# A change to a kernel

A Trainium2 kernel in raw Bass. Each change is traced through the code before it is run; then its result is given, and at the end why.

## The inputs

From the reference program:

~~~python
D_MODEL = 1024
BATCH = 1
SEQ = 1024
DEPTH = 1
HEAD_DIM = 64
Q_BLOCK = 128
EPS = 1e-6
A_HEADS = 8
A_W = A_HEADS * HEAD_DIM
B_HEADS = 8
B_W = B_HEADS * HEAD_DIM
B_Q_RANK = 256
B_KV_RANK = 128
IDX_HEADS = 8
IDX_DIM = 32
IDX_TOPK_MAX = 256
C_GROUPS = ((128, 1), (512, 4), (2048, 16))
C_HEADS_PER_GROUP = 4
C_HEADS = C_HEADS_PER_GROUP * len(C_GROUPS)
C_W = C_HEADS * HEAD_DIM
IN_WIDTHS = (A_W, A_W, A_W, A_HEADS, A_W,
             B_Q_RANK, B_KV_RANK, IDX_DIM, IDX_HEADS, B_W,
             C_W, C_W, C_W, C_W,
             D_MODEL, D_MODEL, D_MODEL)
D_IN = sum(IN_WIDTHS)
kernel_name = "hybrid_fox_dsa_dilated_gated"
F32 = jnp.float32
_drawn_inputs = setup_inputs
def setup_inputs(seed: int = 0) -> dict:
    key = jax.random.key(seed)
    ks = jax.random.split(key, 16)
    nrm = lambda k, shape, fan_in: jax.random.normal(k, shape, F32) * (fan_in ** -0.5)
    return {
        "x": jax.random.normal(ks[0], (BATCH, SEQ, D_MODEL), F32),
        "norm_g": 1.0 + 0.05 * jax.random.normal(ks[1], (DEPTH, D_MODEL), F32),
        "w_in": nrm(ks[2], (DEPTH, D_MODEL, D_IN), D_MODEL),
        "b_forget": 1.0 + 0.5 * jax.random.normal(ks[3], (DEPTH, A_HEADS), F32),
        "g_cq": 1.0 + 0.05 * jax.random.normal(ks[4], (DEPTH, B_Q_RANK), F32),
        "w_uq": nrm(ks[5], (DEPTH, B_Q_RANK, B_W), B_Q_RANK),
        "w_uq_idx": nrm(ks[6], (DEPTH, B_Q_RANK, IDX_HEADS * IDX_DIM), B_Q_RANK),
        "g_ckv": 1.0 + 0.05 * jax.random.normal(ks[7], (DEPTH, B_KV_RANK), F32),
        "w_ukv": nrm(ks[8], (DEPTH, B_KV_RANK, 2 * HEAD_DIM), B_KV_RANK),
        "w_a": nrm(ks[9], (DEPTH, A_W, D_MODEL), A_W),
        "w_b": nrm(ks[10], (DEPTH, B_W, D_MODEL), B_W),
        "w_c": nrm(ks[11], (DEPTH, C_W, D_MODEL), C_W),
        "w_o": nrm(ks[12], (DEPTH, D_MODEL, D_MODEL), D_MODEL),
        "final_g": 1.0 + 0.05 * jax.random.normal(ks[13], (D_MODEL,), F32),
    }
def setup_inputs(seed=0):
    import zlib
    import numpy as np
    out = dict(_drawn_inputs(seed))
    spreads = {}
    factors = {'g_ckv': 6.884}
    for name, (base, spread) in spreads.items():
        noise = np.random.default_rng([zlib.crc32(name.encode()), seed]).standard_normal(out[name].shape)
        drawn = base * np.exp(spread * noise) if base else spread * noise
        out[name] = __import__('jax').numpy.asarray(drawn.astype(out[name].dtype))
    for name, factor in factors.items():
        out[name] = (out[name] * factor).astype(out[name].dtype)
    return out
~~~

## The kernel

This version passes the check below. Parts that the changes do not touch are left out, as marked.

~~~python
from contextlib import ExitStack
import numpy as np
import concourse.bass as bass
from concourse import mybir
P = 128
D = 1024
T = 1024
KC = D // P
TB = T // P
HALF = 512
HD = 64
A_HEADS, B_HEADS, C_HEADS, IDX_HEADS = 8, 8, 12, 8
IDX_DIM = 32
# ... lines 14 to 17 left out
SCALE = HD ** -0.5
C_GROUPS = ((128, 1), (512, 4), (2048, 16))
# ... lines 20 to 23 left out
COL, at = {}, 0
# ... lines 25 to 29 left out
ALU = mybir.AluOpType
ACTF = mybir.ActivationFunctionType
# ... lines 32 to 42 stand in the diff
    plan, uses, blocks = [], [0] * 4, []
    count = {"ring": 0, "tp": 0, "hs": 0, "S": 0, "L": 0, "unit": 0, "z": 0, "zt": 0, "qk": 0}
    tiles, unit_of_tp, units_seen = {}, [], []
# ... lines 46 to 51 left out
    def nxt(name, n=1):
        count[name] += n
        return count[name] - n
    def step(kind, **kw):
        plan.append((kind, kw))
        return kw
# ... lines 58 to 65 left out
        for th in range(2):
# ... lines 67 to 70 left out
    def tile_pieces(kind, c, src, chunks=KC, **kw):
        u = [use(0), use(1)]
        tiles[kind, c] = u
        def read(th):
            name = kind[0] if kind[0] in "zgw" else kind
            if name == "z":
                share = ring()
                step("share", br=kw["br"], c=c, th=th, u=share)
                step("z", c=c, u=u, th=th, zn=nxt("z"), zt=nxt("zt"), share=share, **kw)
                if th:
                    split(kw["br"], c)
            elif kind == "ea":
                step("z_early", c=c, u=u, th=th, zt=nxt("zt"))
            else:
                if name in ("qa", "ka"):
                    kw["n"] = nxt("qk")
                step(name, c=c, u=u, th=th, **kw)
        for base in range(0, chunks, 4):
            nk = min(4, chunks - base)
            last = base + nk == chunks
            blocks.append(dict(kind=kind, nk=nk, c=c, base=base, last=last, done=u[1]))
            n = len(blocks) - 1
            for th in range(2):
                step("block", n=n, base=base, nk=nk, u=u[th], th=th, first=base == 0, last=last, src=src)
                if last:
                    later.append(lambda th=th: read(th))
                    if not defer[0]:
                        flush_later()
                yield
    def tile(*args, **kw):
        for _ in tile_pieces(*args, **kw):
            pass
    fill, owed = [], [0.0]
    def pump(pieces):
        owed[0] += pieces
        while owed[0] >= 1 and fill:
            owed[0] -= 1
            flush_later()
            try:
                next(fill[0])
            except StopIteration:
                fill.pop(0)
                owed[0] += 1
        if not fill:
            owed[0] = 0.0
# ... lines 116 to 120 left out
    picking += [(kind, i) for i in range(2, TB) for kind in ("ties", "mask")]
    def pick():
# ... lines 123 to 129 stand in the diff
            for f in before.get(s, []):
# ... lines 131 to 138 stand in the diff
                units[s - 2]["pv"] = ring()
# ... lines 140 to 146 stand in the diff
                    unit_of_tp.append(x)
# ... lines 148 to 160 stand in the diff
        units, before = [], {}
        for ch in range(NCH[br]):
# ... lines 163 to 167 left out
                    tiles["V" + br, ch, half] = ring()
# ... lines 169 to 171 left out
            before.setdefault(at + 1, []).append(v_turns)
            if br == "a":
                for i in range(4):
                    def bcast(h=2 * ch + i % 2, th=i // 2):
# ... lines 176 to 185 stand in the diff
    def share_turns(br):
        for half in range(2):
            step("share_turn", br=br, half=half, use=ring(), hs=nxt("hs"))
    def merge(br):
        n = NCH[br]
        early = EARLY if br == "a" else 0
        for c in range(early, n):
            for piece, _ in enumerate(tile_pieces("z" + br, c, "h", br=br)):
                for done in {0: (0,)}.get(piece, ()) if early and c == early else ():
                    shared(br, done)
# ... lines 196 to 208 stand in the diff
            step("x_turn", kc=kc, th=th, use=use(kc % 4), hs=nxt("hs"))
    step("phase", name="small")
# ... lines 211 to 213 left out
    for name, first, n in (("cq", 0, 2), ("ckv", 2, 1)):
# ... lines 215 to 225 left out
        step(kind, c=c, th=th, u=ring(), hs=nxt("hs"))
        low[kind, c] = count["hs"]
    for th in range(2):
# ... lines 229 to 244 left out
        for half in range(2):
# ... lines 246 to 259 left out
    while picking:
        pick()
    step("phase", name="a")
    attend("a", lambda: [tile_pieces("ea", c, "h") for c in range(EARLY)])
    step("phase", name="b")
# ... lines 265 to 271 stand in the diff
    pump(2)
    share_turns("b")
    flush()
    step("phase", name="o")
    first_wo = len(blocks)
    for half in range(2):
        for cc in range(KC):
            blocks.append(dict(kind="wo", nk=4, c=cc, half=half))
    step("final", first=first_wo, uses=list(uses), S=count["S"])
    return plan, blocks, dict(unit_of_tp=unit_of_tp, units=units_seen, tiles=tiles, first_wo=first_wo)
def hybrid_layer_kernel(nc, x, norm_g, w_in, b_forget, g_cq, w_uq, w_uq_idx, g_ckv, w_ukv, w_a, w_b, w_c, w_o, final_g,
                        out):
    plan, blocks, info = build_plan()
    tiles, units = info["tiles"], info["units"]
    with ExitStack() as ctx:
        def sb(name, shape, dt=F32, es=ctx):
# ... lines 288 to 292 left out
        hs = sb("hs", [P, 2, KC, T], F32R)
        w_raw = sb("w_raw", [P, RAW, 4, P])
        w_hl = sb("w_hl", [P, SPL, 2, 4, P], F32R)
        score = sb("score", [P, P * TB * (TB + 1) // 2])
# ... lines 297 to 299 left out
        tri_b = sb("tri_b", [P, P], BF16)
        c_tables = sb("c_tables", [P, 9 * HD])
        band, pairs = c_tables[:, 0:2 * P], c_tables[:, 2 * P:3 * P]
        stat = c_tables[:, 3 * P:9 * HD].rearrange("p (g b a h) -> p g b a h", g=3, b=TB, a=2)
# ... lines 304 to 307 left out
        den = wnat
        top8 = sb("top8", [P, 8])
        nmax = sb("nmax", [P, 8])
# ... lines 311 to 313 left out
        def at(kib, name, shape, dt=F32):
            with ExitStack() as es:
                if kib:
                    sb(name + "_below", [P, int(kib * 256)], F32, es)
                return sb(name, shape, dt, es)
# ... lines 319 to 331 left out
        Y = {"c": at(0, "yc", [P, 6, T]), "a": at(0, "ya", [P, 4, T]), "b": at(64, "yb", [P, 4, T])}
        Q = {"c": [at(k, f"qc{k}", [P, T]) for k in (24, 36)],
             "a": [at(k, f"qa{k}", [P, 2, T], F32R) for k in (80, 16)]}
        K = {"c": [at(k, f"kc{k}", [P, T]) for k in (28, 40)],
             "a": [at(k, f"ka{k}", [P, 2, T], F32R) for k in (88, 56)]}
# ... lines 337 to 343 stand in the diff
        bits, cand, keep, pos, val, thr, over, above, carry, need = (state[:, i, :] for i in range(10))
        pos, val, thr, over, need = (t.bitcast(F32) for t in (pos, val, thr, over, need))
        bmc = at(62, "bmc", [P, 2, 2 * P])
        negc = [at(k, f"negc{k}", [P, T]) for k in (44, 48, 52, 64)]
        khb, qb, srow = at(80, "khb", [P, 2, T], F32R), at(88, "qb", [P, 2, 2, HALF], F32R), at(76, "srow", [P, T])
# ... lines 349 to 351 left out
        shareC, selC = at(64, "shareC", [ROWS, T], F32R), at(68, "selC", [ROWS, C_HEADS, HD], F32R)
        YH = {"c": at(0, "ych", [P, 6, T], F32R), "a": at(0, "yah", [P, 4, T], F32R), "b": at(64, "ybh", [P, 4, T], F32R)}
        YL = {"c": at(24, "ycl", [P, 6, T], F32R), "a": at(16, "yal", [P, 4, T], F32R), "b": at(0, "ybl", [P, 4, T], F32R)}
# ... lines 355 to 364 stand in the diff
                  bank[2][:], bank[3][:], bank[0][:], bank[1][:]]
        qb_dram = nc.dram_tensor("qb_scratch", [B_HEADS // 2, 2, P, T], F32R, kind="Internal").ap()
        kb_dram = nc.dram_tensor("kb_scratch", [P, 2, T], F32R, kind="Internal").ap()
# ... lines 368 to 370 left out
        x_in = [sem(f"x_in{i}") for i in range(TB)]
# ... lines 372 to 376 left out
        bank_free = [sem(f"bank_free{i}") for i in range(4)]
        slot_full, slot_free, logit_ready = sem("slot_full"), sem("slot_free"), sem("logit_ready")
# ... lines 379 to 392 left out
        z_tanh, z_mul, mixed, early_done = sem("z_tanh"), sem("z_mul"), sem("mixed"), sem("early_done")
        kv_in, qb_in = sem("kv_in"), [sem(f"qb_in{i}") for i in range(2)]
        iq_in = [sem(f"iq_in{i}") for i in range(2)]
        m_high, m_low, o_full, o_free, res_ready = (sem(n) for n in ("m_high", "m_low", "o_full", "o_free", "res_ready"))
# ... lines 397 to 421 left out
        for n, b in enumerate(blocks):
# ... lines 423 to 428 left out
            elif kind == "small":
                src = [(0, cols(w_in[0], COL["fa"], 32)), (32, cols(w_in[0], COL["widx"], 32)),
                       (64, cols(w_in[0], COL["kidx"], 32)), (96, cols(w_in[0], COL["kidx"], 32))]
            elif kind in ("wa", "wb", "wc"):
                src = [(0, cols({"wa": w_a, "wb": w_b, "wc": w_c}[kind][0], c * P))]
            else:
                src = [(0, cols(w_in[0], COL["za" if kind == "ea" else kind] + (c if kind != "ckv" else 0) * P))]
            arrived[n % RAW] += 16 * len(src)
            loads.append((src, arrived[n % RAW]))
        def v_tokens(br, ch, t, b):
            g = ch // 2 if br == "c" else 0
            if g == 1:
                return t.rearrange("q (x r) -> q r x", r=4)[:, b // 2, (b % 2) * P:(b % 2 + 1) * P]
            return t[:, b * P:(b + 1) * P]
# ... lines 443 to 464 stand in the diff
        for kind, a in plan:
            steps.setdefault(kind, []).append(a)
        last_low = {"w" + br: max(z["hs"] for z in steps["z_split"] if z["br"] == br) + 1 for br in "cab"}
        split_of = {(z["br"], z["c"], z["th"]): z["hs"] for z in steps["z_split"]}
        mix_base = {"a": 0, "b": 2 * KC}
        b_low = max(r["hs"] for r in steps["rms_norm"]) + 2
        last_S, last_pv, last_logit = {}, {}, {}
# ... lines 472 to 478 stand in the diff
        shares = {"c": shareC, "a": rowsT, "b": rowsT}
# ... lines 480 to 484 left out
        def _(sp):
# ... lines 486 to 512 left out
            def then(ins):
                chain[0] += 1
                ins.then_inc(pool_consts, 1)
                pool.wait_ge(pool_consts, chain[0])
# ... lines 517 to 619 left out
        def _(pe):
            def split_product(out_, wh, wl, mh, ml, start, stop):
                pe.matmul(out_, wh, mh, start=start, stop=False)
                pe.matmul(out_, wh, ml, start=False, stop=False)
                return pe.matmul(out_, wl, mh, start=False, stop=stop)
            k = 0
            for kind, a in plan:
# ... lines 627 to 723 left out
                elif kind == "c_bcast":
# ... lines 725 to 727 left out
                    claim(pe, u)
# ... lines 729 to 735 stand in the diff
                                freed(pe, u)
# ... lines 737 to 739 left out
                    if last_slot(a) >= 2:
# ... lines 741 to 773 stand in the diff
                        claim(pe, grp["use"])
                        for j, (row, c) in enumerate(grp["parts"]):
# ... lines 776 to 778 left out
                elif kind == "pv":
                    for grp in a["groups"]:
                        freed(pe, grp["use"])
# ... lines 782 to 799 stand in the diff
                    if a["g"] == 0 and a["half"] == 0:
                        pe.wait_ge(slot_free, units_c[-1]["S"] + 1)
# ... lines 802 to 834 left out
                elif kind == "final":
                    pe.wait_ge(slot_free, a["S"])
                    for half in range(2):
# ... lines 838 to 841 left out
                        for cc, tb in order:
                            if half == 0 and tb == 0:
                                pe.wait_ge(m_low, cc + 1)
                                pe.wait_ge(w_low, a["first"] + cc + 1)
                            if half == 0 and cc == 0 and tb >= 4:
                                b = (2, 3, 0, 1)[tb - 4]
                                pe.wait_ge(bank_free[b], a["uses"][b])
                            if half == 1 and cc == 0:
                                pe.wait_ge(o_free, tb + 1)
# ... lines 851 to 858 stand in the diff
        @block.scalar
        def _(act):
# ... lines 861 to 863 left out
            def then(ins):
                chain[0] += 1
                ins.then_inc(act_chain, 1)
                act.wait_ge(act_chain, chain[0])
            def split_high(upto):
                while done[0] < min(upto, len(blocks)):
                    n = done[0]
                    b = blocks[n]
# ... lines 872 to 878 stand in the diff
                            block_done(act, n - SPL)
                        dst, src = w_hl[:, n % SPL, 0, 0:b["nk"], :], w_raw[:, n % RAW, 0:b["nk"], :]
                    A(dst, src, ACTF.Copy).then_inc(w_high, 1)
            k = counted = 0
            for kind, a in plan:
# ... lines 884 to 897 left out
                elif kind == "x_turn":
                    full(act, a["use"])
                    A(hs[:, 0, a["kc"], a["th"] * HALF:(a["th"] + 1) * HALF], bank[a["use"][0]][:], ACTF.Copy,
# ... lines 901 to 907 stand in the diff
                    dst = small[:] if kind == "small" else c_raw[a["c"]][:]
                    A(dst[:, th * HALF:(th + 1) * HALF], bank[th][:], ACTF.Copy).then_inc(bank_free[th], 1)
# ... lines 910 to 985 left out
                        full(act, tiles["V" + br, a["c"] - 1, 1])
# ... lines 987 to 1017 left out
                elif kind == "logits":
                    if a["br"] == "c" and a["b"] == 0:
                        g = a["ch"] // 2
                        if a["ch"]:
                            act.wait_ge(logit_ready, last_logit["c", a["ch"] - 1] + 1)
# ... lines 1023 to 1025 left out
                        for hh in range(2):
                            A(bmc[:, hh, 0:m.shape[1]], m, ACTF.Copy,
                              scale=float(np.float32(c_slope(2 * a["ch"] + hh)) * np.float32(C_GROUPS[g][1]))
                              ).then_inc(bias_ready, 1)
                elif kind == "exp":
# ... lines 1031 to 1039 stand in the diff
                    for grp in a["groups"]:
                        b = grp["use"][0]
                        n = len(grp["parts"])
                        full(act, grp["use"])
                        turned_room(act, grp)
# ... lines 1045 to 1059 stand in the diff
                        W = P * (j + 3)
                        A(idle_out[:, 0:W], score_of(j + 2), ACTF.Sign, bias=cand[:, j:j + 1].bitcast(F32), scale=-1.0,
                          accum_out=val[:, j:j + 1]).then_inc(act_counted, 1)
                        counted += 1
                        act.wait_ge(act_counted, counted)
                elif kind == "stat_turn":
                    full(act, a["use"])
                    g, half = a["g"], a["half"]
                    y, src = statT[:, g, :], bank[a["use"][0]][0:8, :]
# ... lines 1069 to 1095 left out
                elif kind == "z_early":
# ... lines 1097 to 1101 left out
                    A(tm_early[:, th, :], bank[th][:], ACTF.Tanh, scale=0.5).then_inc(z_tanh, 1)
                elif kind == "z_split":
                    th = a["th"]
                    act.wait_ge(z_mul, a["zn"] + 1)
                    A(YH[a["br"]][:, a["c"], th * HALF:(th + 1) * HALF], tm[:, 2 * th + 1, :], ACTF.Copy).then_inc(high_ready, 1)
                elif kind == "g":
                    br, c, th = a["br"], a["c"], a["th"]
                    full(act, a["u"][th])
                    if c < 2:
# ... lines 1111 to 1125 stand in the diff
                            A(hs[:, 0, cc, :], mT[:, cc, :], ACTF.Copy, scale=0.25).then_inc(m_high, 1)
                        split_high(a["first"] + cc + 1)
                    act.wait_ge(m_low, KC)
                    split_high(a["first"] + 2 * KC)
                    for b in range(TB):
                        act.wait_ge(res_ready, b + 1)
                        A(junk_o, xo[b], ACTF.Square, accum_out=ssq[:, b:b + 1]).then_inc(o_ssq, 1)
# ... lines 1133 to 1135 left out
        def _(dve):
# ... lines 1137 to 1139 left out
            def then(ins):
                chain[0] += 1
                ins.then_inc(dve_chain, 1)
                dve.wait_ge(dve_chain, chain[0])
            def split_low(upto):
                while done[0] < min(upto, len(blocks)):
                    n = done[0]
                    b = blocks[n]
# ... lines 1148 to 1154 stand in the diff
                        src = w_raw[:, n % RAW, 0:b["nk"], :]
                    v.tensor_tensor(lo, src, hi.bitcast(F32), ALU.subtract).then_inc(w_low, 1)
            def next_bit(n):
                if n == 0:
                    dve.wait_ge(pool_causal, PICKS)
                    for j in range(PICKS):
                        W = P * (j + 3)
# ... lines 1162 to 1189 left out
            def m_split_low(cc):
                dve.wait_ge(m_high, cc + 1)
                v.scalar_tensor_tensor(hs[:, 1, cc, :], mT[:, cc, :], 0.25, hs[:, 0, cc, :].bitcast(F32), ALU.mult,
                                       ALU.subtract).then_inc(m_low, 1)
            k = 0
            for kind, a in plan:
# ... lines 1196 to 1219 left out
                elif kind == "x_turn":
                    dve.wait_ge(high_ready, a["hs"] + 1)
                    ts = slice(a["th"] * HALF, (a["th"] + 1) * HALF)
                    b = a["use"][0]
                    v.scalar_tensor_tensor(hs[:, 1, a["kc"], ts], bank[b][:], gn[:, a["kc"]:a["kc"] + 1],
                                           hs[:, 0, a["kc"], ts].bitcast(F32), ALU.mult,
                                           ALU.subtract).then_inc(bank_free[b], 1)
                    if a["hs"] == 2 * KC - 1:
                        for x_turn in steps["x_turn"]:
                            freed(dve, x_turn["use"])
# ... lines 1230 to 1236 stand in the diff
                        full(dve, u)
                        v.tensor_scalar(c_tmp[:, 0, th * HALF:(th + 1) * HALF], bank[u[0]][:], 1.0 / width, EPS, ALU.mult,
                                        ALU.add).then_inc(rms_var, 1)
# ... lines 1240 to 1242 left out
                    for th, u in enumerate(a["u"]):
                        dve.wait_ge(rms_var, n0 + th + 1)
                        dve.sem_inc(bank_free[u[0]], 1)
# ... lines 1246 to 1301 left out
                elif kind == "i_dots":
                    W, i = (a["i"] + 1) * P, a["i"]
                    dve.wait_ge(slot_free, a["S"] + 1)
                    w = wnat[:, i, a["h"]:a["h"] + 1]
                    if a["h"] == 0:
                        v.tensor_scalar(score_of(i), relu_t[:, a["n"] % 2, 0:W], w, None, ALU.mult).then_inc(relu_used, 1)
                    else:
                        dve.wait_ge(relu_used, a["n"] - 5)
                        v.scalar_tensor_tensor(score_of(i), relu_t[:, a["n"] % 2, 0:W], w, score_of(i), ALU.mult,
                                               ALU.add).then_inc(relu_used, 1)
                    if a["h"] == IDX_HEADS - 1:
                        dve.wait_ge(relu_used, a["n"] + 1)
                        dve.sem_inc(score_done, 1)
# ... lines 1315 to 1331 stand in the diff
                    for j in range(PICKS):
                        if j not in BY_ACT:
# ... lines 1334 to 1422 left out
                elif kind == "z_shared":
# ... lines 1424 to 1430 left out
                    dve.sem_inc(bank_free[sh[0]], 1)
                elif kind == "z_split":
                    br, c, th = a["br"], a["c"], a["th"]
                    ts = slice(th * HALF, (th + 1) * HALF)
                    dve.wait_ge(high_ready, a["hs"] + 1)
                    low_of(YL[br][:, c, ts], tm[:, 2 * th + 1, :], YH[br][:, c, ts])
                elif kind == "w":
                    br, c, th = a["br"], a["c"], a["th"]
# ... lines 1439 to 1445 stand in the diff
                        v.scalar_tensor_tensor(so_far, gate, 1.0, bank[th][:], ALU.add, ALU.mult).then_inc(bank_free[th], 1)
                    else:
                        v.scalar_tensor_tensor(gate, gate, 1.0, bank[th][:], ALU.add, ALU.mult).then_inc(bank_free[th], 1)
                        freed(dve, a["u"][th])
# ... lines 1450 to 1457 stand in the diff
                            m_split_low(cc)
                        split_low(a["first"] + cc + 1)
                    split_low(a["first"] + 2 * KC)
                    dve.wait_ge(xo_in, 16 * TB)
                    for b in range(TB):
                        dve.wait_ge(o_full, b + 1)
                        v.tensor_tensor(xo[b][:, 0:HALF], banks8[b], xo[b][:, 0:HALF], ALU.add).then_inc(o_free, 1)
                    for b in range(TB):
                        dve.wait_ge(o_full, TB + b + 1)
                        v.tensor_tensor(xo[b][:, HALF:D], banks8[b], xo[b][:, HALF:D], ALU.add).then_inc(res_ready, 1)
                        dve.wait_ge(o_ssq, b + 1)
                        v.tensor_scalar(rstd[:, 0, b:b + 1], ssq[:, b:b + 1], 1.0 / D, EPS, ALU.mult,
                                        ALU.add).then_inc(o_var, 1)
# ... lines 1471 to 1478 left out
def kernel(**inputs):
# ... lines 1480 to 1485 left out
    for name in _INS:
        a = _np.ascontiguousarray(inputs[name])
        arrays[f"in_{name}_dram"] = a
        args.append(nc.dram_tensor(f"in_{name}_dram", a.shape, _mybir.dt.from_np(a.dtype), kind="ExternalInput").ap())
    for i, (shape, dtype) in enumerate(_OUTS):
        dt = _mybir.dt.from_np(_np.dtype(dtype))
        args.append(nc.dram_tensor(f"out_{i}_dram", shape, dt, kind="ExternalOutput").ap())
# ... lines 1493 to 1495 left out
~~~

## The check

Each version is built for the chip and then run in the instruction-level simulator with its race detector on. The run must end, and the outputs must be finite and agree with the reference within bounds. A version can fail by a data race, a semaphore race, a deadlock, NaN or inf, wrong values, a read of memory that it has not written, or a refusal by the build. The simulator fills memory that was never written with NaN and refuses most reads of bytes that still belong to an earlier tile.

## Change 1, to the kernel above

~~~diff
--- before.py
+++ after.py
@@ -32,11 +32,12 @@
 RAW = 3
 SPL = 3
 EARLY = 1
-RATE_B = 0.84
+RATE_B = 2.2
 PTS = 4
 LOW = 32
 ROWS = P
 NCH = {"a": 4, "b": 4, "c": 6}
+WIDE_UNITS = (((3, 0), (0, HALF)), ((2, 0), (1, HALF)), ((4, 0),), ((5, 0),), ((6, 0),), ((7, 0),))
 def c_slope(h):
     return float(np.float32(2.0 ** (-8.0 * (h + 1) / C_HEADS)))
 def build_plan():
@@ -123,7 +124,16 @@
         if picking:
             kind, n = picking.pop(0)
             step(kind, n=n)
-    def pair_run(units, before, rate):
+    def units_of(br, ch):
+        if br != "c":
+            sets = [[dict(b=b, at=at, W=P * (b + 1)) for b, at in unit] for unit in WIDE_UNITS]
+        elif ch // 2 == 2:
+            sets = [[dict(b=b, at=P * (b % 4), W=P) for b in range(b0, b0 + 4)] for b0 in (0, 4)]
+        else:
+            sets = [[dict(b=b, at=2 * P * (b % 2), W=P * min(b + 1, 2) if ch < 2 else P * (b % 2 + 1))
+                     for b in (b0, b0 + 1)] for b0 in range(0, TB, 2)]
+        return [dict(br=br, ch=ch, b=min(x["b"] for x in segs), segs=segs) for segs in sets]
+    def pair_run(units, before):
         n = len(units)
         defer[0] = True
         for s in range(n + 2):
@@ -131,8 +141,8 @@
                 f()
             if s < n:
                 x = units[s]
-                x["slots"] = 2 if x["W"] > HALF else 1
-                x.update(S=nxt("S", x["slots"]), L=nxt("L", 2), unit=nxt("unit"))
+                x["slots"] = 2 if max(y["at"] + y["W"] for y in x["segs"]) > HALF else 1
+                x.update(S=nxt("S", x["slots"]), L=nxt("L", 2 * len(x["segs"])), unit=nxt("unit"))
                 units_seen.append(x)
                 plan.append(("logits", x))
             if s >= 2:
@@ -140,7 +150,7 @@
                 plan.append(("pv", units[s - 2]))
             if 1 <= s <= n:
                 x = units[s - 1]
-                parts = [(hh, c) for hh in range(2) for c in range(x["W"] // P)]
+                parts = [(hh, y["at"] // P + c) for hh in range(2) for y in x["segs"] for c in range(y["W"] // P)]
                 x["groups"] = []
                 for g0 in range(0, len(parts), 4):
                     x["groups"].append(dict(use=ring(), tp=nxt("tp"), parts=parts[g0:g0 + 4]))
@@ -148,13 +158,16 @@
                 plan.append(("turn", x))
             if s < n:
                 plan.append(("exp", units[s]))
-                if units[s]["br"] == "c" and s % 2 == 1:
-                    pick()
+                if units[s]["br"] == "c":
+                    for _ in range(1 if units[s]["ch"] < 4 else 2):
+                        pick()
             x = units[min(s, n - 1)]
-            if x["br"] == "a" and x["ch"] == NCH["a"] - 1:
-                pump(1 if x["b"] >= 4 else 0)
+            if x["br"] == "a":
+                pump(2 if x["ch"] < NCH["a"] - 1 else 1 if x["b"] >= 4 else 0)
+            elif x["br"] == "c":
+                pump(6 if x["ch"] == NCH["c"] - 2 else 3)
             else:
-                pump(2 * rate)
+                pump(RATE_B)
             flush_later()
         defer[0] = False
     def attend(br, after):
@@ -176,10 +189,8 @@
                         tiles["negc", h, th] = ring()
                         step("c_bcast", h=h, th=th, u=tiles["negc", h, th])
                     before.setdefault(at - 5 + i if ch else 0, []).append(bcast)
-            for b in range(TB):
-                W = {0: P * min(b + 1, 2), 1: P * (b % 2 + 1), 2: P}[ch // 2] if br == "c" else P * (b + 1)
-                units.append(dict(br=br, ch=ch, b=b, W=W))
-        pair_run(units, before, 0.8)
+            units += units_of(br, ch)
+        pair_run(units, before)
         flush()
     def qkv(br, ch):
         return [tile_pieces(w + br, ch, "h") for w in "qkv"]
@@ -196,13 +207,13 @@
                 yield
         yield from tile_pieces("g" + br, 0, "h", br=br)
         for c in range(KC):
-            if c + 1 < KC:
-                yield from tile_pieces("g" + br, c + 1, "h", br=br)
-            if br == "b" and c == KC - 2:
-                step("m_split", chunks=range(4))
-            yield from tile_pieces("w" + br, c, "y", chunks=n, br=br, gate=tiles["g" + br, c])
-            if br == "b" and c == KC - 2:
-                step("m_split", chunks=range(4, KC - 2))
+            ahead = {KC - 3: (KC - 2, KC - 1), KC - 2: (), KC - 1: ()} if br == "b" else {KC - 1: ()}
+            for g in ahead.get(c, (c + 1,)):
+                yield from tile_pieces("g" + br, g, "h", br=br)
+            for th, _ in enumerate(tile_pieces("w" + br, c, "y", chunks=n, br=br, gate=tiles["g" + br, c])):
+                if br == "b" and c >= KC - 3:
+                    step("m_split", chunk=2 * (c - KC + 3) + th)
+                yield
     step("phase", name="x")
     for th in range(2):
         for kc in range(KC):
@@ -265,7 +276,7 @@
     share_turns("a")
     fill.append(merge("a"))
     pump(3)
-    pair_run([dict(br="b", ch=ch, b=b, W=(b + 1) * P) for ch in range(NCH["b"]) for b in range(TB)], {}, RATE_B)
+    pair_run([unit for ch in range(NCH["b"]) for unit in units_of("b", ch)], {})
     flush()
     step("phase", name="b_merge")
     fill.append(merge("b"))
@@ -337,7 +348,7 @@
         V = {"c": [at(k, f"vc{k}", [P, TB, P]) for k in (32, 44)], "a": [at(k, f"va{k}", [P, TB, P]) for k in (68, 24)],
              "b": at(96, "vb", [P, TB, HD])}
         VT = {"c": at(48, "vtc", [P, T]), "a": at(72, "vta", [P, T])}
-        PR = {"c": at(52, "pc", [P, 2, 2 * P]), "a": at(28, "pa", [P, 2, T]), "b": at(32, "pb", [P, 2, T])}
+        PR = {"c": at(64, "pc", [P, 2, HALF]), "a": at(28, "pa", [P, 2, T]), "b": at(32, "pb", [P, 2, T])}
         PT = {"c": at(54, "ptc", [P, 4, 4, P]), "a": at(36, "pta", [P, 4, 4, P]), "b": at(40, "ptb", [P, 4, 4, P])}
         idle_out, ties = at(96, "idle_out", [P, T], BF16), at(96, "ties", [P, T], F16)
         idle_out8, state = at(71, "idle_out8", [P, 6 * P], U8), at(71.75, "state", [P, 10, PICKS], I32)
@@ -355,10 +366,10 @@
         tm, tm_early = at(48, "tm", [P, 4, HALF]), at(72, "tm_early", [P, 2, HALF])
         ms = at(56, "ms", [P, 2, T])
         mT = at(16, "mT", [P, KC, T])
-        wo_hl = [at(64, "wo0", [P, 2, KC, HALF], F32R), at(16, "wo1", [P, 2, KC, HALF], F32R)]
+        wo_hl = [at(64, "wo0", [P, KC, 2, HALF], F32R), at(16, "wo1", [P, KC, 2, HALF], F32R)]
         xo_a, xo_b = at(48, "xo_a", [P, 4, D]), at(0, "xo_b", [P, 4, D])
         xo = [(xo_a if b < 4 else xo_b)[:, b % 4, :] for b in range(TB)]
-        fg, junk_o = score[:, 0:D], score[:, D:2 * D]
+        fg, junk_o, last_gate = score[:, 0:D], score[:, D:2 * D], score[:, 2 * D:3 * D]
         bank = [psum(f"bank{i}", HALF) for i in range(4)]
         slot = [psum(f"slot{i}", T) for i in range(2)]
         banks8 = [slot[0][:, 0:HALF], slot[0][:, HALF:T], slot[1][:, 0:HALF], slot[1][:, HALF:T],
@@ -443,22 +454,34 @@
         def score_of(i):
             o = P * i * (i + 1) // 2
             return score[:, o:o + P * (i + 1)]
-        def logit_bias(u, hh):
+        def wo_of(half, cc):
+            return wo_hl[half][:, (cc + KC // 2) % KC]
+        def gate_of(br, c, th):
+            if br == "b" and c == KC - 1:
+                return last_gate[:, th * HALF:(th + 1) * HALF]
+            return tm[:, 2 * (c % 2) + th, :]
+        def logit_bias(u, seg, hh):
             if u["br"] == "a":
-                return negc[(2 * u["ch"] + hh) % 4][:, 0:u["W"]]
+                return negc[(2 * u["ch"] + hh) % 4][:, 0:seg["W"]]
             if u["br"] == "b":
-                return score_of(u["b"])
-            return bmc[:, hh, 0:P] if u["ch"] // 2 == 2 else bmc[:, hh, 2 * P - u["W"]:2 * P]
-        def stats_of(u, hh):
+                return score_of(seg["b"])
+            return bmc[:, hh, 0:P] if u["ch"] // 2 == 2 else bmc[:, hh, 2 * P - seg["W"]:2 * P]
+        def logit_of(u, j, hh):
+            return u["L"] + hh * len(u["segs"]) + j
+        def stats_of(u, j, hh):
+            b = u["segs"][j]["b"]
             if u["br"] == "c":
                 h4 = 2 * (u["ch"] % 2) + hh
-                return stat[:, u["ch"] // 2, u["b"], 0, h4:h4 + 1], stat[:, u["ch"] // 2, u["b"], 1, h4:h4 + 1]
-            k, h = (u["L"] + hh) % 8, 2 * u["ch"] + hh
-            return nmax[:, k:k + 1], den[:, u["b"], h:h + 1]
-        def slot_of(u, hh):
+                return stat[:, u["ch"] // 2, b, 0, h4:h4 + 1], stat[:, u["ch"] // 2, b, 1, h4:h4 + 1]
+            k, h = logit_of(u, j, hh) % 8, 2 * u["ch"] + hh
+            return nmax[:, k:k + 1], den[:, b, h:h + 1]
+        def slot_of(u, seg, hh):
+            cols = slice(seg["at"], seg["at"] + seg["W"])
             if u["slots"] == 2:
-                return u["S"] + hh, slot[(u["S"] + hh) % 2][:, 0:u["W"]]
-            return u["S"], slot[u["S"] % 2][:, hh * HALF:hh * HALF + u["W"]]
+                return slot[(u["S"] + hh) % 2][:, cols]
+            return slot[u["S"] % 2][:, hh * HALF:(hh + 1) * HALF][:, cols]
+        def slot_number(u, hh):
+            return u["S"] + hh if u["slots"] == 2 else u["S"]
         def last_slot(u):
             return u["S"] + u["slots"] - 1
         steps = {}
@@ -472,7 +495,7 @@
         for u in units:
             last_S[u["br"], u["ch"]] = last_slot(u)
             last_pv[u["br"], u["ch"]] = u["pv"]
-            last_logit[u["br"], u["ch"]] = u["L"] + 1
+            last_logit[u["br"], u["ch"]] = logit_of(u, len(u["segs"]) - 1, 1)
         units_c = [u for u in units if u["br"] == "c"]
         stat_uses = [a["use"] for a in steps["stat_turn"]]
         share_uses = {br: [a["use"] for a in steps["share_turn"] if a["br"] == br] for br in "cab"}
@@ -729,7 +752,7 @@
                     pe.matmul(bank[u[0]][:], sel[:, a["h"], 0:1].to_broadcast([ROWS, P]), rowsT[:, th * HALF:(th + 1) * HALF],
                               start=True, stop=True).then_inc(bank_full[u[0]], 1)
                 elif kind == "logits":
-                    br, W = a["br"], a["W"]
+                    br = a["br"]
                     if br != "b" and a["b"] == 0:
                         for w in "qk":
                             for u in tiles[w + br, a["ch"]]:
@@ -741,33 +764,35 @@
                         pe.wait_ge(slot_free, last_slot(a) - 1)
                     if br == "c":
                         g, qt, kt = a["ch"] // 2, Q[br][a["ch"] % 2], K[br][a["ch"] % 2]
-                        for hh in range(2):
-                            rows = slice(HD * hh, HD * hh + HD)
-                            if g == 0:
-                                keys = kt[rows, (a["b"] + 1) * P - W:(a["b"] + 1) * P]
-                            elif g == 1:
-                                keys = kt[rows, :].rearrange("q (x r) -> q r x", r=4)[:, a["b"] // 2, 0:W]
-                            else:
-                                keys = v_tokens(br, a["ch"], kt[rows, :], a["b"])
-                            ins = pe.matmul(slot_of(a, hh)[1], v_tokens(br, a["ch"], qt[rows, :], a["b"]), keys,
-                                            start=True, stop=True)
+                        for seg in a["segs"]:
+                            b, W = seg["b"], seg["W"]
+                            for hh in range(2):
+                                rows = slice(HD * hh, HD * hh + HD)
+                                if g == 0:
+                                    keys = kt[rows, (b + 1) * P - W:(b + 1) * P]
+                                elif g == 1:
+                                    keys = kt[rows, :].rearrange("q (x r) -> q r x", r=4)[:, b // 2, 0:W]
+                                else:
+                                    keys = v_tokens(br, a["ch"], kt[rows, :], b)
+                                ins = pe.matmul(slot_of(a, seg, hh), v_tokens(br, a["ch"], qt[rows, :], b), keys,
+                                                start=True, stop=True)
                         ins.then_inc(slot_full, 1)
                     else:
-                        if br == "a":
-                            tq = slice(a["b"] * P, (a["b"] + 1) * P)
-                            qt, kt = Q["a"][a["ch"] % 2][:, :, tq], K["a"][a["ch"] % 2]
-                        else:
-                            tq = slice(a["b"] % 4 * P, (a["b"] % 4 + 1) * P)
-                            qt, kt = qb[:, a["b"] // 4, :, tq], khb
-                        for c0 in range(0, W, HALF):
-                            c1 = min(W, c0 + HALF)
-                            for n, (qp, kp) in enumerate(((0, 0), (0, 1), (1, 0))):
-                                for hh in range(2):
-                                    rows = slice(HD * hh, HD * hh + HD)
-                                    ins = pe.matmul(slot_of(a, hh)[1][:, c0:c1], qt[rows, qp, :], kt[rows, kp, c0:c1],
-                                                    start=n == 0, stop=n == 2)
-                                    if n == 2 and c1 == W and (hh or a["slots"] == 2):
-                                        ins.then_inc(slot_full, 1)
+                        for seg in a["segs"]:
+                            b, W = seg["b"], seg["W"]
+                            if br == "a":
+                                qt, kt = Q["a"][a["ch"] % 2][:, :, b * P:(b + 1) * P], K["a"][a["ch"] % 2]
+                            else:
+                                qt, kt = qb[:, b // 4, :, b % 4 * P:(b % 4 + 1) * P], khb
+                            for c0 in range(0, W, HALF):
+                                c1 = min(W, c0 + HALF)
+                                for n, (qp, kp) in enumerate(((0, 0), (0, 1), (1, 0))):
+                                    for hh in range(2):
+                                        rows = slice(HD * hh, HD * hh + HD)
+                                        ins = pe.matmul(slot_of(a, seg, hh)[:, c0:c1], qt[rows, qp, :], kt[rows, kp, c0:c1],
+                                                        start=n == 0, stop=n == 2)
+                                        if n == 2 and c1 == W and seg is a["segs"][-1] and (hh or a["slots"] == 2):
+                                            ins.then_inc(slot_full, 1)
                 elif kind == "turn":
                     pe.wait_ge(slot_free, last_slot(a) + 1)
                     for grp in a["groups"]:
@@ -782,18 +807,17 @@
                     if a["br"] != "b":
                         freed(pe, tiles["V" + a["br"], a["ch"], 1])
                     claim(pe, a["pv"])
-                    n = a["W"] // P
-                    first = a["b"] + 1 - n
-                    if a["br"] == "c" and a["ch"] // 2 == 1:
-                        first = a["b"] // 2 * 2
                     at_part = {part: (grp["tp"] % PTS, j) for grp in a["groups"] for j, part in enumerate(grp["parts"])}
-                    for c in range(n):
-                        for hh in range(2):
-                            t, j = at_part[hh, c]
-                            cols = slice(HD * hh, HD * hh + HD)
-                            values = V["b"][:, c, :] if a["br"] == "b" else V[a["br"]][a["ch"] % 2][:, first + c, cols]
-                            ins = pe.matmul(bank[a["pv"][0]][cols, 0:P], values, PT[a["br"]][:, t, j, :],
-                                            start=c == 0, stop=c == n - 1)
+                    for i, seg in enumerate(a["segs"]):
+                        n = seg["W"] // P
+                        first = seg["b"] // 2 * 2 if a["br"] == "c" and a["ch"] // 2 == 1 else seg["b"] + 1 - n
+                        for c in range(n):
+                            for hh in range(2):
+                                t, j = at_part[hh, seg["at"] // P + c]
+                                cols = slice(HD * hh, HD * hh + HD)
+                                values = V["b"][:, c, :] if a["br"] == "b" else V[a["br"]][a["ch"] % 2][:, first + c, cols]
+                                ins = pe.matmul(bank[a["pv"][0]][cols, i * P:(i + 1) * P], values, PT[a["br"]][:, t, j, :],
+                                                start=c == 0, stop=c == n - 1)
                     ins.then_inc(bank_full[a["pv"][0]], 1)
                 elif kind == "stat_turn":
                     claim(pe, a["use"])
@@ -851,8 +875,8 @@
                                 if tb == 0:
                                     pe.wait_ge(w_low, a["first"] + 2 * KC)
                             tk = slice(tb * P, (tb + 1) * P)
-                            w = wo_hl[half]
-                            ins = split_product(banks8[tb], hs[:, 0, cc, tk], hs[:, 1, cc, tk], w[:, 0, cc, :], w[:, 1, cc, :],
+                            w = wo_of(half, cc)
+                            ins = split_product(banks8[tb], hs[:, 0, cc, tk], hs[:, 1, cc, tk], w[:, 0, :], w[:, 1, :],
                                                 cc == 0, cc == KC - 1)
                             if cc == KC - 1:
                                 ins.then_inc(o_full, 1)
@@ -872,7 +896,7 @@
                     done[0] += 1
                     act.wait_ge(raw_in[n % RAW], loads[n][1])
                     if b["kind"] == "wo":
-                        dst = wo_hl[b["half"]][:, 0, b["c"], :]
+                        dst = wo_of(b["half"], b["c"])[:, 0, :]
                         src = w_raw[:, n % RAW].rearrange("p k c -> p (k c)")
                     else:
                         if n >= SPL:
@@ -901,7 +925,7 @@
                       scale=gn[:, a["kc"]:a["kc"] + 1]).then_inc(high_ready, 1)
                 elif kind == "block":
                     if a["th"] == 0:
-                        split_high(min(a["n"] + SPL, info["first_wo"]))
+                        split_high(min(a["n"] + SPL, info["first_wo"] + KC // 2))
                 elif kind in ("cq", "ckv", "small"):
                     th = a["th"]
                     full(act, a["u"][th])
@@ -1031,9 +1055,11 @@
                     if a["unit"]:
                         full(act, units[a["unit"] - 1]["groups"][-1]["use"])
                     for hh in range(2):
-                        act.wait_ge(logit_ready, a["L"] + hh + 1)
-                        mx, dn = stats_of(a, hh)
-                        ins = A(PR[a["br"]][:, hh, 0:a["W"]], slot_of(a, hh)[1], ACTF.Exp, bias=mx, scale=-1.0, accum_out=dn)
+                        for j, seg in enumerate(a["segs"]):
+                            act.wait_ge(logit_ready, logit_of(a, j if a["slots"] == 2 else len(a["segs"]) - 1, hh) + 1)
+                            mx, dn = stats_of(a, j, hh)
+                            ins = A(PR[a["br"]][:, hh, seg["at"]:seg["at"] + seg["W"]], slot_of(a, seg, hh), ACTF.Exp, bias=mx,
+                                    scale=-1.0, accum_out=dn)
                         if hh or a["slots"] == 2:
                             ins.then_inc(slot_free, 1)
                 elif kind == "turn":
@@ -1045,15 +1071,23 @@
                         A(PT[a["br"]][:, grp["tp"] % PTS, 0:n, :].rearrange("p c q -> p (c q)"), bank[b][:, 0:n * P],
                           ACTF.Copy).then_inc(bank_free[b], 1)
                 elif kind == "pv":
-                    br, ch, b = a["br"], a["ch"], a["b"]
+                    br, ch, segs = a["br"], a["ch"], a["segs"]
                     full(act, a["pv"])
-                    y, src = Y[br][:, ch, :], bank[a["pv"][0]][:, 0:P]
-                    if br == "c" and ch // 2 == 2:
-                        y = y.rearrange("q (u c) -> q c u", c=16)[:, 2 * b:2 * b + 2, :]
-                        src = src.rearrange("q (c u) -> q c u", c=2)
+                    y, src = Y[br][:, ch, :], bank[a["pv"][0]][:, 0:P * len(segs)]
+                    if br == "c":
+                        b, n = a["b"], len(segs)
+                        if ch // 2 == 2:
+                            y = y.rearrange("q (u c) -> q c u", c=16)[:, 2 * b:2 * (b + n), :]
+                            src = src.rearrange("q (c u) -> q c u", c=2 * n)
+                        elif ch // 2 == 1:
+                            y = y.rearrange("q (x r) -> q r x", r=4)[:, b // 2, :]
+                        else:
+                            y = y[:, b * P:(b + n) * P]
+                        ins = A(y, src, ACTF.Copy)
                     else:
-                        y = v_tokens(br, ch, y, b)
-                    A(y, src, ACTF.Copy).then_inc(bank_free[a["pv"][0]], 1)
+                        for i, seg in enumerate(segs):
+                            ins = A(y[:, seg["b"] * P:(seg["b"] + 1) * P], src[:, i * P:(i + 1) * P], ACTF.Copy)
+                    ins.then_inc(bank_free[a["pv"][0]], 1)
                 elif kind == "bit":
                     act.wait_ge(cand_ready, a["n"] + 1)
                     for j in BY_ACT:
@@ -1111,15 +1145,15 @@
                         act.wait_ge(low_ready, last_low["w" + br])
                     elif br == "c":
                         freed(act, tiles["w" + br, c - 2][th])
-                    else:
+                    elif br == "a" or c < KC - 1:
                         act.wait_ge(mixed, mix_base[br] + 2 * (c - 2) + th + 1)
-                    A(tm[:, 2 * (c % 2) + th, :], bank[th][:], ACTF.Tanh, scale=0.5).then_inc(bank_free[th], 1)
+                    A(gate_of(br, c, th), bank[th][:], ACTF.Tanh, scale=0.5).then_inc(bank_free[th], 1)
                 elif kind == "m_split":
+                    cc = a["chunk"]
                     for u in tiles["gb", KC - 1]:
                         full(act, u)
-                    for cc in a["chunks"]:
-                        act.wait_ge(mixed, mix_base["b"] + 2 * cc + 2)
-                        A(hs[:, 0, cc, :], mT[:, cc, :], ACTF.Copy, scale=0.25).then_inc(m_high, 1)
+                    act.wait_ge(mixed, mix_base["b"] + 2 * cc + 2)
+                    A(hs[:, 0, cc, :], mT[:, cc, :], ACTF.Copy, scale=0.25).then_inc(m_high, 1)
                 elif kind == "final":
                     for cc in range(KC):
                         if cc >= KC - 2:
@@ -1148,7 +1182,7 @@
                     done[0] += 1
                     dve.wait_ge(w_high, n + 1)
                     if b["kind"] == "wo":
-                        hi, lo = wo_hl[b["half"]][:, 0, b["c"], :], wo_hl[b["half"]][:, 1, b["c"], :]
+                        hi, lo = wo_of(b["half"], b["c"])[:, 0, :], wo_of(b["half"], b["c"])[:, 1, :]
                         src = w_raw[:, n % RAW].rearrange("p k c -> p (k c)")
                     else:
                         hi, lo = w_hl[:, n % SPL, 0, 0:b["nk"], :], w_hl[:, n % SPL, 1, 0:b["nk"], :]
@@ -1230,7 +1264,7 @@
                         dve.sem_inc(low_ready, 2 * KC)
                 elif kind == "block":
                     if a["th"] == 0:
-                        split_low(min(a["n"] + SPL, info["first_wo"]))
+                        split_low(min(a["n"] + SPL, info["first_wo"] + KC // 2))
                 elif kind == "rms_sum":
                     width = P * a["n"]
                     for th, u in enumerate(a["u"]):
@@ -1315,17 +1349,18 @@
                 elif kind == "logits":
                     for hh in range(2):
                         slope = 2.0 ** (-(2 * a["ch"] + hh + 1)) if a["br"] == "b" else 1.0
-                        s, o = slot_of(a, hh)
-                        dve.wait_ge(slot_full, s + 1)
+                        dve.wait_ge(slot_full, slot_number(a, hh) + 1)
                         if a["br"] == "a" and a["b"] in (0, 4):
                             freed(dve, tiles["negc", 2 * a["ch"] + hh, a["b"] // 4])
                         if a["br"] == "c" and a["b"] == 0:
                             dve.wait_ge(bias_ready, 2 * a["ch"] + hh + 1)
-                        if a["br"] == "a":
-                            diagonal = o[:, a["W"] - P:a["W"]]
-                            then(v.tensor_tensor(diagonal, diagonal, tri_b[:], ALU.add))
-                        v.tensor_tensor_reduce(o, o, logit_bias(a, hh), -slope, 0.0, ALU.add, ALU.min,
-                                               stats_of(a, hh)[0]).then_inc(logit_ready, 1)
+                        for j, seg in enumerate(a["segs"]):
+                            o = slot_of(a, seg, hh)
+                            if a["br"] == "a":
+                                diagonal = o[:, seg["W"] - P:seg["W"]]
+                                then(v.tensor_tensor(diagonal, diagonal, tri_b[:], ALU.add))
+                            v.tensor_tensor_reduce(o, o, logit_bias(a, seg, hh), -slope, 0.0, ALU.add, ALU.min,
+                                                   stats_of(a, j, hh)[0]).then_inc(logit_ready, 1)
                 elif kind == "bit":
                     next_bit(a["n"])
                     dve.wait_ge(cand_ready, a["n"] + 1)
@@ -1439,7 +1474,7 @@
                     ts = slice(th * HALF, (th + 1) * HALF)
                     full(dve, a["u"][th])
                     freed(dve, a["gate"][th])
-                    gate, so_far = tm[:, 2 * (c % 2) + th, :], ms[:, c % 2, ts]
+                    gate, so_far = gate_of(br, c, th), ms[:, c % 2, ts]
                     if br == "c":
                         if c >= 2:
                             dve.wait_ge(m_stored[c % 2], 16 * (c // 2))
@@ -1450,8 +1485,7 @@
                         dve.wait_ge(m_loaded[c % 2], 16 * ((KC // 2 if br == "b" else 0) + c // 2 + 1))
                         v.tensor_tensor(mT[:, c, ts] if br == "b" else so_far, so_far, gate, ALU.add).then_inc(mixed, 1)
                 elif kind == "m_split":
-                    for cc in a["chunks"]:
-                        m_split_low(cc)
+                    m_split_low(a["chunk"])
                 elif kind == "final":
                     for cc in range(KC):
                         if cc >= KC - 2:
~~~

### Trace

1. Hunks in order.
 - Constants: `RATE_B` 2.2 and `WIDE_UNITS`.
 - `units_of`: units become lists of segments. `slots`, `L`, `parts`, picks and pump rates follow.
 - `merge`: in "b", gates 6 and 7 come before `w` 5; `m_split` is per chunk.
 - `PR["c"]` goes from 52 KiB to 64 KiB, [P,2,512]. `wo_hl` becomes [P,KC,2,HALF]. `last_gate` is in `score`.
 - Helpers `wo_of`, `gate_of`, `logit_of`, `slot_of`, `slot_number`.
 - PE logits, pv and final; ACT exp, pv, g and m_split; DVE logits, w and m_split. Early `wo` splits up to `first_wo + KC // 2`.

2. Unit shapes. Wide unit 0 holds b=3 (columns 0:512) and b=0 (512:640). Unit 1 holds b=2 (0:384) and b=1 (512:768). Then 4, 5, 6 and 7 stand alone. The maximum end always exceeds 512, so `slots` is 2. In "c", groups 0 and 1 give four units, group 2 gives two of four segments. Ends are at most 512, so `slots` is 1. All eight blocks appear once per chunk.

3. Semaphore `slot_full`. A wide unit increments at `n == 2 and c1 == W and seg is a["segs"][-1]` for both hh: 2 increments for 2 slots. For b=7, c0=0 has c1=512, not W=1024, so only c0=512 counts. In "c", one increment sits on the last matmul for one slot. DVE waits for `slot_number(a, hh) + 1`. Matmuls complete in program order, so the last one covers the earlier segments.

4. Slot reuse. For S=4, `last_slot(a) - 1` is 4, so slots 0 to 3 are freed before slots 4 and 5 are written. For a "c" unit at S=2 the wait is 1, freeing slot 0. ACT increments only after its last segment of an hh or unit. The counts match.

5. Can DVE and ACT meet in one logit bank? In "c" both segments of one hh share a bank. Exp waits there for `len(a["segs"]) - 1`, so hh 0 of a two-segment unit waits for L+2, after both reductions. DVE then moves to hh 1 in the other bank. In a wide unit, segment 1 starts at 512, another 2 KiB bank, so waiting per segment suffices. The Trainium skill's PSUM page forbids two engines on one bank × quadrant; none occurs here.

6. Do row tiles collide? hh 0 and hh 1 use partitions 0:64 and 64:128 as contraction rows. In "c" hh 0 writes only `0:HALF` and hh 1 only `HALF:T`. In wide units they use different slots. No bank receives both row tiles without a wait between.

7. `has_written` in pv: segments share a bank at `i * P`. Segment 1's start clears bits in its quadrants, but segment 0 has finished accumulating, and the PSUM page says that bits, not data, are cleared. hh 0 and 1 write partitions 0:64 and 64:128, separate quadrants. Four segments make 512 columns, exactly one bank.

8. pv data. In group 0, b=1 has at=256, W=256; its parts are chunks 2 and 3; `first` is 0. Group 1 takes `b // 2 * 2`. Group 2 has n=1, first=b, and chunk b%4. `at_part` uses the same chunk numbers as `parts`. Unit 1's gap at 384:512 is never a part, so nothing unwritten is read.

9. Output patterns. Group 2 unit b=4, n=4: y residues 8:16 × 64 and src (8, 64), 512 each. Group 1: `b // 2` selects 256 positions against 256 columns. Group 0: `b * P:(b + 2) * P`. Wide units copy each 128 columns to its own b, with the increment on the last copy.

10. Transposed tiles: b=7 gives 16 parts in 4 groups, equal to PTS. pv(s-2) is planned before turn(s-1), so `turned_room` can be met. Exp still waits for the previous unit's last group before overwriting `PR`.

11. `nmax` has 8 columns; a two-segment unit takes 4. A unit two later reuses them after its slots were freed, and ACT increments `slot_free` after the exps that read them.

12. `negc`: unit 0 (b=0) needs columns 0:512 and waits half 0; the unit with b=4 waits half 1. Broadcasts for chunk 2 fall at steps 7 to 10, after chunk 0's units 0 to 5. The overwrite wait itself is left out.

13. Pumps: "a" does 6 × 2 = 12 pieces, "c" 4 × 3 or 2 × 6 = 12, exactly three tiles of four pieces. `v_turns` at at+1 precede the next V tile's read, also in the two-unit chunk 4: six pieces first, then the turns, then the rest. `VT` is guarded by `full(act, tiles["V" + br, a["c"] - 1, 1])`.

14. `PR["c"]` covers 64 to 68 KiB. Printed neighbours: `bmc` ends at 64, `selC` starts at 68, `shareC` overlaps at 64. share_turns come after attention, and ACT has evacuated the last turns by then, so PE's reads are complete. An early fill of `shareC` stands in left-out lines; other occupants cannot be ruled out.

15. Merge "b". Gate 6 uses `tm` columns 0 and 1 after waiting for mixed of c=4, planned earlier. Gate 7 goes to `score[:, 2 * D:3 * D]`, 2048:3072 of 4608. Its last readers are the "b" logits, all before exps that ACT has run. `fg` and `junk_o` lie below 2048.

16. m_split: `w` has chunks=4, so two pieces per c, giving chunks 0 to 5. Gate 7's matmuls are planned before `w` 5, so overwriting `hs` after `full` is reachable. Chunk 5 at c=7 needs mixed of c=5, already planned. Chunks 6 and 7 remain in final. No waiting cycle appears.

17. Early `wo`. The last block n=first_wo-1 allows done up to first_wo+2, so wo 0 and 1 split early. They land at indices 4 and 5: 80 to 88 KiB. `khb` was there, but its reads ended with the "b" attention. `YH["b"]`, at 64 to 80, is still read by `w` 7 and is not touched.

18. Does wo 4, at index 0 (64 KiB), overwrite `YH["b"]` under `w` 7? Its raw slot needs wo 1's low split, which is now early, so that chain alone gives no order. The passing version wrote wo 0 to the same 64 KiB at the start of final, also with no printed wait, and ACT reads mT[6] with none printed. The wait must stand in left-out lines, such as the handling of `step("phase", name="o")` or the SP loads. If it is in the phase step, wo 4 is covered, being split in final. If it gates SP's first wo load, the early split of wo 0 would wait for `w` 7 and hang. Unseen; no verdict rests on it.

19. Other unseen users of `a["b"]`: lines 737 to 739 and GpSimd's `qb` reload. Reads at b=0 and b=4 still exist as unit values, while b=3 does not.

20. Weighing: counts, banks, shapes and aliases close on printed lines. The riskiest access is the later `wo` split over `YH["b"]`; the first ones are closed by `wo_of` placing them at 80 KiB, and the rest keep their position in final. The forecast is a pass, with residual doubt for a hang or race through the left-out waits.

Verdict before the run: it passes the check (chance of passing: 75 in 100).

### Result

The version passed the check. It also gave the right result on a Trainium2 chip.

## Why change 1 passed

A near version failed with a data race:

~~~text
PsumBankConflict: PSUM bank conflict (core 0): Activation READ(slot0) and the earlier DVE WRITE(slot0) both use PSUM bank 4, partitions 0-31, and nothing orders them: the earlier instruction is DVE instruction #134 and engine Activation is only synchronized with DVE instructions through #133.
[cut]
~~~

From that version to this one:

~~~diff
--- before.py
+++ after.py
@@ -1057,5 +1057,5 @@
                     for hh in range(2):
                         for j, seg in enumerate(a["segs"]):
-                            act.wait_ge(logit_ready, logit_of(a, j, hh) + 1)
+                            act.wait_ge(logit_ready, logit_of(a, j if a["slots"] == 2 else len(a["segs"]) - 1, hh) + 1)
                             mx, dn = stats_of(a, j, hh)
                             ins = A(PR[a["br"]][:, hh, seg["at"]:seg["at"] + seg["W"]], slot_of(a, seg, hh), ACTF.Exp, bias=mx,
~~~

The weakest place is the packing of several "c" blocks into one PSUM bank. For `slots == 1`, `slot_of` puts every segment of one `hh` inside the same 512-column half of a slot. DVE reduces and writes back those segments one after another, raising `logit_ready` once per segment. ACT's exp of segment 0 reads the same bank.

The kept line waits for `logit_of(a, j if a["slots"] == 2 else len(a["segs"]) - 1, hh) + 1`. For two segments and `hh` 0 that is L+2, so DVE has finished the bank; its next writes, for `hh` 1, go to the other half. In wide units segment 1 starts at column 512, another bank, so a wait per segment is enough.

The near version waited for `logit_of(a, j, hh) + 1`, L+1 for segment 0. Its message shows an Activation read of slot0, bank 4, ordered only through DVE #133 while DVE #134 writes that bank. Likely this is segment 0's exp against segment 1's `tensor_tensor_reduce` in a "c" unit; the message does not name the step.

The deciding rule is the Trainium skill's on PSUM: two engines must not use one bank × quadrant at once, even in disjoint columns. The message reports the same rule. The near version on a chip: not run.

The trace in hindsight. The forecast was right. Step 5 decided it: the wait for L+2 and the 512 boundary of wide units.

Step 13 is false for the last "a" chunk: "6 × 2 = 12 pieces". `pump` gets 1 only for `b >= 4`, at four units plus the two tail steps, so 6. Its "4 × 3 or 2 × 6" also omits "c" chunk 5, which reaches 12 as (2 + 2) × 3.

Step 14's printed neighbours omit `negc64`, also at 64 KiB and used in "a".

Steps 12, 14, 18 and 19 leaned on left-out lines. The result settles their doubts, including the `wo` split over `YH["b"]`, as far as the simulator's race check and one correct chip run go; which unseen wait orders it stays unknown.

To carry over. When several blocks are packed into one unit with a semaphore count per block, check whether the blocks share a PSUM bank and quadrant: if the writing engine does not wait for the reads in between, the reading engine must wait for the other engine's last write there, not for its own segment's count.
